# A change to a kernel

A Trainium2 kernel in Tile. Each change is traced through the code before it is run; then its result is given, and at the end why.

## The inputs

From the reference program:

~~~python
D_MODEL = 1024
BATCH = 1
SEQ = 1024
DEPTH = 1
ML_H = 4
ML_HD = D_MODEL // 8
ML_W = ML_H * ML_HD
ML_CONV = 4
ML_CHUNK = 64
ATT_H = 8
ATT_KV = 2
ATT_HD = 64
ATT_W = ATT_H * ATT_HD
WINDOW = 128
ATT_BLOCK = WINDOW
ROPE_THETA = 10000.0
MIX_W = ML_W + ATT_W
IN_COLS = 4 * ML_W + 2 * ML_H + ATT_W + 2 * ATT_KV * ATT_HD
D_FF = 2816
FFN_CONV = 3
N_MOD = 6
RMS_EPS = 1e-6
kernel_name = "hybrid_mlstm_swa_convffn_layer"
_drawn_inputs = setup_inputs
def setup_inputs(seed: int = 0) -> dict:
    key = jax.random.key(seed)
    ks = jax.random.split(key, 24)
    f32 = jnp.float32
    nrm = lambda k, shp, s: jax.random.normal(k, shp, f32) * s
    gain = lambda k, shp: 1.0 + 0.05 * jax.random.normal(k, shp, f32)
    L = DEPTH
    f_bias = jnp.linspace(3.0, 6.0, ML_H, dtype=f32)[None, :] + nrm(ks[7], (L, ML_H), 0.1)
    return {
        "x": nrm(ks[0], (BATCH, SEQ, D_MODEL), 1.0),
        "c": nrm(ks[1], (BATCH, D_MODEL), 1.0),
        "w_ada": nrm(ks[2], (L, D_MODEL, N_MOD * D_MODEL), 0.5 * D_MODEL ** -0.5),
        "b_ada": nrm(ks[3], (L, N_MOD * D_MODEL), 0.02),
        "pre_mix_g": gain(ks[4], (L, D_MODEL)),
        "w_in": nrm(ks[5], (L, D_MODEL, IN_COLS), D_MODEL ** -0.5),
        "ml_conv_w": nrm(ks[6], (L, ML_CONV, 2 * ML_W), ML_CONV ** -0.5),
        "ml_conv_b": nrm(ks[8], (L, 2 * ML_W), 0.02),
        "ml_i_b": nrm(ks[9], (L, ML_H), 0.1),
        "ml_f_b": f_bias,
        "ml_norm_g": gain(ks[10], (L, ML_H, ML_HD)),
        "attn_sinks": nrm(ks[11], (L, ATT_H), 1.0),
        "attn_norm_g": gain(ks[12], (L, ATT_W)),
        "w_out": nrm(ks[13], (L, MIX_W, D_MODEL), MIX_W ** -0.5),
        "post_mix_g": gain(ks[14], (L, D_MODEL)),
        "pre_ffn_g": gain(ks[15], (L, D_MODEL)),
        "w_up": nrm(ks[16], (L, D_MODEL, 2 * D_FF), D_MODEL ** -0.5),
        "ffn_conv_w": nrm(ks[17], (L, FFN_CONV, 2 * D_FF), FFN_CONV ** -0.5),
        "ffn_conv_b": nrm(ks[18], (L, 2 * D_FF), 0.02),
        "w_down": nrm(ks[19], (L, D_FF, D_MODEL), D_FF ** -0.5),
        "post_ffn_g": gain(ks[20], (L, D_MODEL)),
    }
def setup_inputs(seed=0):
    import zlib
    import numpy as np
    out = dict(_drawn_inputs(seed))
    spreads = {}
    factors = {'pre_mix_g': 3.941,
     'ml_conv_b': 64.0,
     'ml_i_b': 200.0,
     'ml_norm_g': 7.908,
     'attn_sinks': 22.9,
     'attn_norm_g': 4.366,
     'post_mix_g': 4.058,
     'pre_ffn_g': 2.942,
     'ffn_conv_b': 7.449,
     'post_ffn_g': 4.208}
    for name, (base, spread) in spreads.items():
        noise = np.random.default_rng([zlib.crc32(name.encode()), seed]).standard_normal(out[name].shape)
        drawn = base * np.exp(spread * noise) if base else spread * noise
        out[name] = __import__('jax').numpy.asarray(drawn.astype(out[name].dtype))
    for name, factor in factors.items():
        out[name] = (out[name] * factor).astype(out[name].dtype)
    return out
~~~

## The kernel

This version passes the check below. Parts that the changes do not touch are left out, as marked.

~~~python
import math
from contextlib import ExitStack
import numpy as np
import concourse.bass as bass
import concourse.tile as tile
from concourse import mybir
from concourse._compat import with_exitstack
F32 = mybir.dt.float32
F32R = mybir.dt.float32r
AF = mybir.ActivationFunctionType
ALU = mybir.AluOpType
AX = mybir.AxisListType
PSUM = bass.MemoryType.PSUM
DRAM = bass.MemoryType.DRAM
P = 128
D = 1024
S = 1024
NB = S // P
KD = D // P
ML_H = 4
HD = 128
ATT_H = 8
DFF = 2816
NFF = DFF // P
EPS = 1e-6
NEG = -1e30
C_BADA = 0
C_PREMIX = C_BADA + 48
C_PREFFN = C_PREMIX + 8
C_POSTMIX = C_PREFFN + 8
C_POSTFFN = C_POSTMIX + 8
C_MIXG = C_POSTFFN + 8
C_MLCW = C_MIXG + 8
C_MLCB = C_MLCW + 32
C_FCW = C_MLCB + 8
C_FCB = C_FCW + 3 * 2 * NFF
NCOL = C_FCB + 2 * NFF
K_ID = 0
K_COS = K_ID + 128
K_SIN = K_COS + 256
NCONST = K_SIN + 256
VG = 264
VW = HD + 2
ATT0 = ML_H * VW
MIXC = ATT0 + 512
@with_exitstack
def layer_kernel(
    ctx: ExitStack,
    tc: tile.TileContext,
    x: bass.AP,
    xt: bass.AP,
    w_ada: bass.AP,
    c: bass.AP,
    w_vg: bass.AP,
    w_in: bass.AP,
    w_out: bass.AP,
    w_up: bass.AP,
    w_down: bass.AP,
    cols: bass.AP,
    rows: bass.AP,
    consts: bass.AP,
    out: bass.AP,
    dbg=None,
):
    nc = tc.nc
    V, A, G, T = nc.vector, nc.scalar, nc.gpsimd, nc.tensor
    def f(ap):
        return ap.bitcast(F32)
    def bc(ap, axis, shape):
        return ap.unsqueeze(axis).to_broadcast(shape)
    def split(hi, lo, src, eng=V):
        return A.copy(hi, src), eng.tensor_tensor(lo, src, f(hi), op=ALU.subtract)
    def mm3(ps, lh, ll, rh, rl, first, last):
        T.matmul(ps, lh, rh, start=first, stop=False)
        T.matmul(ps, lh, rl, start=False, stop=False)
        return T.matmul(ps, ll, rh, start=False, stop=last)
    def rstd_of(dst, ssq, n):
        G.tensor_scalar(dst, ssq, 1.0 / n, EPS, op0=ALU.mult, op1=ALU.add)
        G.tensor_tensor(dst, dst, neghalf[:, : dst.shape[1]], op=ALU.pow)
    cp = ctx.enter_context(tc.tile_pool(name="const", bufs=1))
    drp = ctx.enter_context(tc.tile_pool(name="scratch", bufs=1, space=DRAM))
    ident = cp.tile([P, P], F32, name="ident")
    cv = cp.tile([P, NCOL], F32, name="cv")
    rw = cp.tile([P, 16], F32, name="rw")
    ones = cp.tile([P, P], F32, name="ones")
    neghalf = cp.tile([P, 8], F32, name="neghalf")
    mod = cp.tile([P, 48], F32, name="mod")
    gains = cp.tile([P, 4, 8], F32, name="gains")
    nsink = cp.tile([P, 8], F32, name="nsink")
    g_mix, g_ffn, p_mix, p_ffn = (gains[:, i, :] for i in range(4))
    g_dram = drp.tile([2, D], F32, name="g_dram")
    u_dram = drp.tile([2, 32, P], F32, name="u_dram")
    x1_dram = drp.tile([S, D], F32, name="x1_dram")
    hp = ctx.enter_context(tc.tile_pool(name="hT", bufs=1))
    mixp = ctx.enter_context(tc.tile_pool(name="mix", bufs=1))
    wp = ctx.enter_context(tc.tile_pool(name="w", bufs=1))
    px = ctx.enter_context(tc.tile_pool(name="psum_x", bufs=1, space=PSUM))
    adap = tc.alloc_tile_pool(name="ada", bufs=1, side="right")
    py = tc.alloc_tile_pool(name="psum_y", bufs=1, space=PSUM)
    mm = lambda name: px.tile([P, 512], F32, tag="mm", bufs=2, name=name)
    pB = lambda name: px.tile([P, 512], F32, tag="B", bufs=2, name=name)
    pA = lambda name: py.tile([P, 512], F32, tag="A", bufs=2, name=name)
    pC = lambda name: py.tile([P, 512], F32, tag="C", bufs=2, name=name)
    def block_tile(b, name):
        return mixp.tile([P, MIXC], F32, tag=f"mix{b}", name=name)
    def transposed_pair(i, name):
        return tuple(hp.tile([P, KD, 512], F32R, tag=f"{part}{i}", name=f"{name}{part}{i}") for part in ("hi", "lo"))
    def w_raw(name):
        return wp.tile([P, 4 * VG], F32, tag="raw", bufs=3, name=name)
    def w_pair(name):
        return tuple(wp.tile([P, 4 * VG], F32R, tag=part, bufs=3, name=f"{name}{part}") for part in ("hi", "lo"))
    rests = {}
    def w_unit(src, w, name, engs=(V,), dst=None):
        raw = w_raw(f"{name}raw")
        nc.sync.dma_start(raw[:, :w], src)
        hi, lo = (dst or w_pair)(name)
        n = w // len(engs)
        for i, eng in enumerate(engs):
            s = slice(i * n, (i + 1) * n)
            rests[name] = split(hi[:, s], lo[:, s], raw[:, s], eng)[1]
        return hi, lo
    cb = adap.tile([P, D], F32, name="cb")
    ubk = adap.tile([P, 4 + S], F32, name="ubk")
    yp = tc.alloc_tile_pool(name="first_qk", bufs=1, side="right")
    ap0 = tc.alloc_tile_pool(name="start", bufs=1, side="right")
    xT = ap0.tile([P, KD, S], F32, name="xT")
    ch8, th8 = (ap0.tile([KD, P], F32, name=n) for n in ("ch8", "th8"))
    eps = ap0.tile([P, 1], F32, name="eps")
    V.memset(ones, 1.0)
    V.memset(neghalf, -0.5)
    V.memset(eps, EPS)
    def ada_load(j, w):
        nc.sync.dma_start(w, w_ada[j * P : (j + 1) * P, :])
        return w
    def ada_sum(j, w):
        return V.scalar_tensor_tensor(w, w, 0.5, cb, op0=ALU.mult, op1=ALU.mult, accum_out=mod[:, j : j + 1])
    def behind(dma, mm_):
        tc.add_manual_dep(dma.ins, mm_.ins.name, mybir.DependencyInfo(mybir.DependencyClass.Sync, mybir.DependencyReason.DATA), reason="load in step")
    def order(later, earlier):
        tc.add_manual_dep(later.ins, earlier.ins.name, mybir.DependencyInfo(mybir.DependencyClass.NoSync, mybir.DependencyReason.DATA), reason="order")
    def mod_shift(part, k0, k1):
        s = slice(8 * part + k0, 8 * part + k1)
        V.tensor_tensor(mod[:, s], mod[:, s], cv[:, C_BADA + 8 * part + k0 : C_BADA + 8 * part + k1], op=ALU.add)
    def mod_gain(dst, part, base, k0, k1, plus):
        mod_shift(part, k0, k1)
        V.scalar_tensor_tensor(
            dst[:, k0:k1], mod[:, 8 * part + k0 : 8 * part + k1], plus,
            cv[:, base + k0 : base + k1], op0=ALU.add, op1=ALU.mult,
        )
    units = []
    NU = 22
    def ensure(n):
        while len(units) < min(n, NU):
            u = len(units)
            if u in (4, 5):
                units.append(w_unit(w_vg[u - 4], 4 * VG, f"w{u}"))
            else:
                units.append(w_unit(w_in[u if u < 4 else u - 2], 1024, f"w{u}"))
    front = tc.manual_schedule()
    front.__enter__()
    hT = [transposed_pair(i, "hT") for i in range(2)]
    ssq = cp.tile([P, NB], F32, name="ssq")
    rst = cp.tile([P, NB], F32, name="rst")
    gb = cp.tile([P, KD], F32, name="gb")
    sqs = [block_tile(i, f"sq{i}")[:, :D] for i in (0, 1, 3)]
    acc = block_tile(2, "acc")[:, :D]
    def x_load(k):
        nc.sync.dma_start(xT[:, k, :], xt[k * P : (k + 1) * P, :])
    def ada_tile(k, i, j):
        if k % 4 == 0:
            return ap0.tile([P, D], F32, tag=f"w{i}", name=f"ada{j}")
        return block_tile((4, 6, 0)[k % 4 - 1] + i, f"ada{j}")[:, :D]
    adas = {}
    def ada_pair(k, which=(0, 1)):
        for i in which:
            j = (8 + k, k)[i]
            adas[j] = ada_load(j, ada_tile(k, i, j))
    first = []
    def first_load(u, i):
        if len(first) <= u:
            raw = w_raw(f"w{u}raw")
            units.append(w_pair(f"w{u}"))
            first.append((raw, *units[u]))
        c = slice(512 * i, 512 * (i + 1))
        nc.sync.dma_start(first[u][0][:, c], w_in[u][:, c])
    def first_split(u, i):
        raw, hi, lo = (t[:, 512 * i : 512 * (i + 1)] for t in first[u])
        return lambda: A.copy(hi, raw), lambda: V.tensor_tensor(lo, raw, f(hi), op=ALU.subtract)
    nc.scalar.dma_start(ch8, c.rearrange("o (k m) -> (o k) m", k=KD))
    x_load(0)
    nc.sync.dma_start(ident, consts[:, K_ID : K_ID + P])
    for k in range(1, KD):
        x_load(k)
    ada_pair(0, (0,))
    nc.sync.dma_start(cv, cols)
    ada_pair(0, (1,))
    first_load(0, 0)
    ada_pair(1, (0,))
    first_load(1, 0)
    ada_pair(1, (1,))
    first_load(0, 1)
    first_load(1, 1)
    ada_pair(2)
    nc.sync.dma_start(rw, rows.to_broadcast([P, 16]))
    def shift_gain(k):
        c = slice(k, k + 1)
        V.tensor_tensor(mod[:, c], mod[:, c], cv[:, C_BADA + k : C_BADA + k + 1], op=ALU.add)
        V.scalar_tensor_tensor(g_mix[:, c], mod[:, 8 + k : 9 + k], cv[:, C_PREMIX + k : C_PREMIX + k + 1], gb[:, c], op0=ALU.mult, op1=ALU.add)
    halves_ = [slice(512 * t, 512 * (t + 1)) for t in range(2)]
    def h_scale(k, ts, r):
        V.scalar_tensor_tensor(xT[:, k, ts], xT[:, k, ts], g_mix[:, k : k + 1], r, op0=ALU.mult, op1=ALU.mult)
    def h_part(k, t):
        hk = xT[:, k, halves_[t]]
        hi, lo = (part[:, k, :] for part in hT[t])
        sh = mod[:, k : k + 1]
        return (
            lambda: A.activation(hi, hk, AF.Identity, bias=sh),
            lambda: V.scalar_tensor_tensor(lo, hk, sh, f(hi), op0=ALU.add, op1=ALU.subtract),
        )
    def x_square(k, ts):
        A.activation((acc if k == 0 else sqs[k % 3])[:, ts], xT[:, k, ts], AF.Square)
    def x_add(k, ts):
        V.tensor_tensor(acc[:, ts], acc[:, ts], sqs[k % 3][:, ts], op=ALU.add)
    whole = slice(0, S)
    warm = pC("warm")
    x_square(0, whole)
    A.activation(th8, ch8, AF.Tanh, scale=0.5)
    V.scalar_tensor_tensor(ch8, th8, 1.0, ch8, op0=ALU.add, op1=ALU.mult)
    cbs = []
    for h in range(2):
        cbs.append((mm, pB)[h](f"cb{h}"))
        for i in range(4):
            k = 4 * h + i
            T.matmul(cbs[h][:, i * P : (i + 1) * P], ident[:KD, k : k + 1].to_broadcast([KD, P]), ch8, start=True, stop=True)
    for i in range(13):
        T.matmul(warm[:, :P], ones, ones, start=True, stop=True)
    x_square(1, whole)
    x_add(1, whole)
    for k in range(2, KD - 1):
        x_square(k, whole)
        x_add(k, whole)
        if k in (3, 4):
            h = k - 3
            A.copy(cb[:, 512 * h : 512 * (h + 1)], cbs[h])
    k = KD - 1
    for t in range(2):
        x_square(k, halves_[t])
    for t in range(2):
        x_add(k, halves_[t])
        pss = pA(f"ss{t}")
        bs = slice(4 * t, 4 * t + 4)
        for b in range(4 * t, 4 * t + 4):
            T.matmul(pss[:, b : b + 1], acc[:, b * P : (b + 1) * P], ones[:, 0:1], start=True, stop=True)
        A.activation(rst[:, bs], pss[:, bs], AF.Identity, bias=eps, scale=1.0 / D)
        G.tensor_tensor(rst[:, bs], rst[:, bs], neghalf[:, bs], op=ALU.pow)
    ada_pair(3)
    rbc = block_tile(3, "rbc")[:, :D]
    rbs = [p("rb") for p in (mm, pB)]
    for b in range(NB):
        T.matmul(rbs[b // 4][:, b % 4 * P : (b % 4 + 1) * P], rst[:, b : b + 1].to_broadcast([P, P]), ident, start=True, stop=True)
    for i in range(5):
        T.matmul(warm[:, :P], ones, ones, start=True, stop=True)
    V.scalar_tensor_tensor(gb, cv[:, C_BADA + 8 : C_BADA + 16], 1.0, cv[:, C_PREMIX : C_PREMIX + 8], op0=ALU.add, op1=ALU.mult)
    def ada_sums(k):
        for j in (8 + k, k):
            ada_sum(j, adas[j])
            yield
        shift_gain(k)
    for _ in ada_sums(0):
        pass
    second_sums = ada_sums(1)
    next(second_sums)
    w0, w1 = first_split(0, 0), first_split(1, 0)
    w0[0]()
    h0, h1 = h_part(0, 0), h_part(0, 1)
    h_scale(0, halves_[0], rbs[0])
    h0[0]()
    w0[1]()
    h0[1]()
    A.copy(rbc[:, :512], rbs[0])
    w1[0]()
    w1[1]()
    h_scale(0, halves_[1], rbs[1])
    h1[0]()
    h1[1]()
    A.copy(rbc[:, 512:], rbs[1])
    for _ in second_sums:
        pass
    def h_chunk(k):
        if k and k + 3 < KD:
            ada_pair(k + 3)
        sums = ada_sums(k + 2) if k + 2 < KD else iter(())
        if k + 1 < KD:
            h_scale(k + 1, whole, rbc)
            for t in range(2):
                cast, rest = h_part(k + 1, t)
                cast()
                next(sums, None)
                rest()
        next(sums, None)
        if k == 0:
            for u in range(2):
                for do in first_split(u, 1):
                    do()
        ensure({1: 3, 3: 4}.get(k, 0))
    ada_left = list(range(16, 48))
    def ada_bg(pool, after=None):
        j = ada_left.pop(0)
        did = ada_sum(j, ada_load(j, pool.tile([P, D], F32, tag="w", bufs=2, name=f"ada{j}")))
        if after is not None:
            order(did, after)
    ends = {}
    def token_group(u, n, evac):
        (h0, l0), (h1, l1) = units[u], units[u + 1]
        uh = [h0[:, : 4 * n].rearrange("p (k n) -> p k n", k=4), h1[:, : 4 * n].rearrange("p (k n) -> p k n", k=4)]
        ul = [l0[:, : 4 * n].rearrange("p (k n) -> p k n", k=4), l1[:, : 4 * n].rearrange("p (k n) -> p k n", k=4)]
        pairs = [(b, h) for p in (0, NB - 2) for h in range(2) for b in (p, p + 1)]
        todo = pairs[:4] + [(b, h) for b in range(2, NB - 2) for h in range(2)] + pairs[4:]
        tiles = {}
        for b, h in todo:
            hi, lo = hT[b // 4]
            ts = slice((b % 4) * P, (b % 4 + 1) * P)
            if b not in tiles:
                tiles[b] = mm(f"tg{u}_{b}")
            ps = tiles[b]
            for k in range(4 * h, 4 * h + 4):
                ends[u, b] = mm3(ps[:, :n], hi[:, k, ts], lo[:, k, ts], uh[h][:, k % 4, :], ul[h][:, k % 4, :], k == 0, k == KD - 1)
            if h:
                evac(b, ps)
    pkv = [p(f"kv{i}") for i in range(2) for p in (pA, pC)]
    pv = [p(f"v{i}") for i in range(2) for p in (mm, pB)]
    def passes(k):
        if k == 0:
            return [(n, b) for t in range(2) for n in range(2) for b in range(4 * t, 4 * t + 4)]
        return [(n, b) for n in ((0, 1) if k < KD - 1 else (1, 0)) for b in range(NB)]
    for k in range(KD):
        h_chunk(k)
        for n, b in passes(k):
                hi, lo = hT[b // 4]
                ts = slice((b % 4) * P, (b % 4 + 1) * P)
                uh, ul = (part[:, (k % 4) * 256 : (k % 4 + 1) * 256] for part in units[2 * (k // 4) + n])
                ps = (pkv, pv)[n][b // 2][:, 256 * (b % 2) : 256 * (b % 2 + 1)]
                mm3(ps, hi[:, k, ts], lo[:, k, ts], uh, ul, k == 0 and b % 2 == 0, k == KD - 1 and b % 2 == 1)
    V.tensor_scalar(nsink, rw[:, 8:16], -1.0, None, op0=ALU.mult)
    front.__exit__(None, None, None)
    ap0.release()
    mix = [block_tile(b, f"mix{b}") for b in range(NB)]
    vscale = 0.25 / math.sqrt(HD)
    def mix_v(b):
        return mix[b][:, :ATT0].rearrange("p (h v) -> p h v", h=ML_H)
    def mix_chunk(b, k):
        return mix_v(b)[:, k, :HD] if k < ML_H else mix[b][:, ATT0 + (k - ML_H) * P : ATT0 + (k - ML_H + 1) * P]
    ap_ = tc.alloc_tile_pool(name="att", bufs=1, side="right")
    khi = ap_.tile([P, S], F32R, name="khi")
    klo = ap_.tile([P, S], F32R, name="klo")
    vat = ap_.tile([P, NB, 2, 65], F32, name="vat")
    G.memset(vat[:, :, :, 64:65], 1.0)
    trig = ap_.tile([P, 2, NB, 32], F32, name="trig")
    nc.scalar.dma_start(trig.rearrange("p t b f -> p (t b f)"), consts[:, K_COS:])
    cos, sin = trig[:, 0], trig[:, 1]
    gates = cp.tile([P, 64], F32, name="gates")
    def rope(dst, src, b, nh):
        cb_ = cos[:, b, :].unsqueeze(1).unsqueeze(1).to_broadcast([P, nh, 2, 32])
        sb_ = sin[:, b, :].unsqueeze(1).to_broadcast([P, nh, 32])
        ta = ap_.tile([P, 256], F32, tag="ra", bufs=2, name=f"ra{b}_{nh}")
        tb = ap_.tile([P, 256], F32, tag="rb", bufs=2, name=f"rb{b}_{nh}")
        ta = ta[:, : nh * 64].rearrange("p (h t f) -> p h t f", h=nh, t=2)
        tb = tb[:, : nh * 64].rearrange("p (h t f) -> p h t f", h=nh, t=2)
        V.tensor_tensor(ta, src, cb_, op=ALU.mult)
        V.tensor_tensor(tb[:, :, 0, :], src[:, :, 1, :], sb_, op=ALU.mult)
        V.tensor_tensor(tb[:, :, 1, :], src[:, :, 0, :], sb_, op=ALU.mult)
        G.tensor_tensor(dst[:, :, 0, :], ta[:, :, 0, :], tb[:, :, 0, :], op=ALU.subtract)
        G.tensor_tensor(dst[:, :, 1, :], ta[:, :, 1, :], tb[:, :, 1, :], op=ALU.add)
    krs = {}
    def k_turn(b):
        ps = pkv[b // 2][:, 256 * (b % 2) : 256 * (b % 2 + 1)]
        kr = krs[b] = ap_.tile([P, 256], F32, tag="qr", bufs=2, name=f"kr{b}")
        rope(kr[:, :P].rearrange("p (h t f) -> p h t f", h=2, t=2),
             ps[:, :P].rearrange("p (h t f) -> p h t f", h=2, t=2), b, 2)
        A.copy(vat[:, b, :, :64], ps[:, P : 2 * P].rearrange("p (v d) -> p v d", v=2))
    def k_split(b):
        pk = pB(f"pk{b}")
        T.transpose(pk[:, :P], krs[b][:, :P], ident)
        ts = slice(b * P, (b + 1) * P)
        split(khi[:, ts], klo[:, ts], pk[:, :P])
    later = ap_.tile([P, P], F32, name="later")
    G.memset(later, 1.0)
    G.affine_select(later, later, pattern=[[1, P]], compare_op=ALU.is_ge, fill=0.0, base=-1, channel_multiplier=-1)
    rsta = cp.tile([P, NB], F32, name="rsta")
    marks = []
    def att_front(gi, b, ps):
        qr = ap_.tile([P, 256], F32, tag="qr", bufs=2, name=f"qr{gi}_{b}")
        rope(qr.rearrange("p (h t f) -> p h t f", h=4, t=2),
             ps[:, :256].rearrange("p (h t f) -> p h t f", h=4, t=2), b, 4)
        pq = pB(f"pq{gi}_{b}")
        for i in range(2):
            T.transpose(pq[:, i * P : (i + 1) * P], qr[:, i * P : (i + 1) * P], ident)
        qhi = ap_.tile([P, 256], F32R, tag="qhi", bufs=2, name=f"qhi{gi}_{b}")
        qlo = ap_.tile([P, 256], F32R, tag="qlo", bufs=2, name=f"qlo{gi}_{b}")
        A.activation(qhi, pq[:, :256], AF.Copy, scale=0.125)
        marks.append(V.scalar_tensor_tensor(qlo, pq[:, :256], 0.125, f(qhi), op0=ALU.mult, op1=ALU.subtract))
        ngm = ap_.tile([P, 4], F32, tag="ngm", bufs=3, name=f"ngm{gi}_{b}")
        mx = ap_.tile([P, 4], F32, tag="mx", bufs=3, name=f"mx{gi}_{b}")
        es = ap_.tile([P, 4], F32, tag="es", bufs=4, name=f"es{gi}_{b}")
        sinks = rw[:, 8:16].rearrange("p (v j) -> p j v", v=2)[:, 2 * gi : 2 * gi + 2, :]
        nsk = nsink.rearrange("p (v j) -> p j v", v=2)[:, 2 * gi : 2 * gi + 2, :]
        sm = ap_.tile([P, 4, P], F32, tag="sm", bufs=4, name=f"sm{gi}_{b}")
        kn = P if b == 0 else 2 * P
        ks = slice((b + 1) * P - kn, (b + 1) * P)
        pss = [pA(f"s{gi}_{b}_{v}")[:, : 2 * kn].rearrange("p (j k) -> p j k", j=2) for v in range(2)]
        for i in range(2):
            for n, (qt, kt) in enumerate(((qhi, khi), (qhi, klo), (qlo, khi))):
                for v in range(2):
                    r = slice(64 * v, 64 * v + 64)
                    T.matmul(pss[v][:, i, :], qt[r, i * P : (i + 1) * P], kt[r, ks], start=n == 0, stop=n == 2)
        smv = sm.rearrange("p (j v) k -> p v j k", v=2)
        for v in range(2):
            si = smv[:, v]
            if b == 0:
                A.copy(si, pss[v])
                G.affine_select(si, si, pattern=[[0, 2], [-1, P]], compare_op=ALU.is_ge, fill=NEG, base=0, channel_multiplier=1)
            else:
                A.copy(si, pss[v][:, :, P:])
                V.copy_predicated(si, bc(later.bitcast(mybir.dt.uint32), 1, [P, 2, P]), pss[v][:, :, :P])
        V.tensor_reduce(mx, sm, axis=AX.X, op=ALU.max)
        V.scalar_tensor_tensor(ngm.rearrange("p (j v) -> p j v", v=2), mx.rearrange("p (j v) -> p j v", v=2), -1.0, nsk, op0=ALU.mult, op1=ALU.min)
        for i in range(4):
            A.activation(sm[:, i, :], sm[:, i, :], AF.Exp, bias=ngm[:, i : i + 1])
        V.tensor_tensor(es.rearrange("p (j v) -> p j v", v=2), ngm.rearrange("p (j v) -> p j v", v=2), sinks, op=ALU.add)
        A.activation(es, es, AF.Exp)
        return sm, es
    def att_back(gi, b, sm, den):
        pt = pB(f"pt{gi}_{b}").rearrange("p (a b) -> p a b", a=4)
        for i in range(4):
            T.transpose(pt[:, i, :], sm[:, i, :], ident)
        pT = ap_.tile([P, 4, P], F32, tag="pT", bufs=4, name=f"pT{gi}_{b}")
        A.copy(pT, pt)
        pTs = [(pT, vat[:, max(b - 1, 0)])]
        if b:
            pN = ap_.tile([P, 4, P], F32, tag="pT", bufs=4, name=f"pN{gi}_{b}")
            G.affine_select(pN, pT, pattern=[[0, 4], [1, P]], compare_op=ALU.is_ge, fill=0.0, base=0, channel_multiplier=-1)
            G.affine_select(pT, pT, pattern=[[0, 4], [-1, P]], compare_op=ALU.is_ge, fill=0.0, base=-1, channel_multiplier=1)
            pTs.insert(0, (pN, vat[:, b]))
        po = pC(f"po{gi}_{b}")[:, :260].rearrange("p (j v d) -> p j v d", j=2, v=2)
        for i in range(4):
            for n, (pt_, va) in enumerate(pTs):
                T.matmul(po[:, i // 2, i % 2, :], pt_[:, i, :], va[:, i % 2, :], start=n == 0, stop=n == len(pTs) - 1)
        V.tensor_tensor(den.rearrange("p (j v) -> p j v", v=2), den.rearrange("p (j v) -> p j v", v=2), po[:, :, :, 64], op=ALU.add)
        V.reciprocal(den, den)
        V.tensor_tensor(
            mix[b][:, ATT0:].rearrange("p (v g j d) -> p g v j d", v=2, g=2, j=2)[:, gi],
            po.rearrange("p j v d -> p v j d")[:, :, :, :64],
            bc(den.rearrange("p (j v) -> p v j", v=2), 3, [P, 2, 2, 64]),
            op=ALU.mult,
        )
        if gi == 1:
            sq = ap_.tile([P, 4, P], F32, tag="sm", bufs=4, name=f"asq{b}")
            A.activation(sq.rearrange("p a b -> p (a b)"), mix[b][:, ATT0:], AF.Square, accum_out=ssq[:, b : b + 1])
            rstd_of(rsta[:, b : b + 1], ssq[:, b : b + 1], 512)
            G.tensor_scalar(mix[b][:, ATT0:], mix[b][:, ATT0:], rsta[:, b : b + 1], 0.0, op0=ALU.mult, op1=ALU.add)
    def v_evac(b, p, ps):
        A.activation(mix_v(b)[:, 2 * p : 2 * p + 2, :HD], ps.rearrange("p (h v) -> p h v", h=2), AF.Copy, scale=vscale)
    second = tc.manual_schedule(engines={mybir.EngineType.DVE})
    second.__enter__()
    ensure(6)
    for b in range(NB):
        v_evac(b, 1, pv[b // 2][:, 256 * (b % 2) : 256 * (b % 2 + 1)])
    def v_gates(b, ps):
        v_evac(b, 0, ps[:, :256])
        A.copy(gates.rearrange("p (g b) -> p g b", g=8)[:, :, b], ps[:, 256:264])
        if b + 2 < NB:
            k_turn(b + 2)
        k_split(b)
        if b == 6:
            ensure(8)
        ada_bg(ap_)
        if b == 3:
            ensure(7)
    for b in range(NB):
        G.memset(mix_v(b)[:, :, HD : HD + 1], vscale)
    k_turn(0)
    k_turn(1)
    token_group(4, VG, v_gates)
    V.tensor_tensor(gates.rearrange("p (g b) -> p g b", g=8), gates.rearrange("p (g b) -> p g b", g=8), bc(rw[:, 0:8], 2, [P, 8, NB]), op=ALU.add)
    ensure(8)
    second.__exit__(None, None, None)
    rows_ = []
    def att_group(u, gi):
        pending = []
        def ev(b, ps):
            pending.append((gi, b, *att_front(gi, b, ps)))
            for _ in range(1 + gi):
                ada_bg(ap_, marks[-1])
            if len(pending) > 2:
                att_back(*pending.pop(0))
            if gi == 1 and b == 3:
                rows_.extend(gates_rows())
            if gi == 1 and b == 7:
                gates_columns(*rows_)
        token_group(u, 256, ev)
# ... lines 501 to 503 left out
    gcol = cp.tile([P, 4, 32], F32, name="gcol")
    gt_ = yp.tile([P, D], F32, tag="yk", name="gate_rows")
    R = 32
# ... lines 507 to 513 left out
    A.activation(tA, tA, AF.Exp)
    V.tensor_scalar(tB, tA, 2.0, None, op0=ALU.add)
    V.reciprocal(tB, tB)
    V.tensor_tensor(tA, tA, tB, op=ALU.mult)
    V.tensor_tensor(tB, tA, tA, op=ALU.mult)
    V.tensor_scalar(tC, tB, 1.0 / 17.0, None, op0=ALU.mult)
    for n in (15, 13, 11, 9, 7, 5, 3):
        V.scalar_tensor_tensor(tC, tC, 1.0 / n, tB, op0=ALU.add, op1=ALU.mult)
    V.scalar_tensor_tensor(tC, tC, 1.0, tA, op0=ALU.add, op1=ALU.mult)
    V.tensor_scalar(tA, gf_, 0.0, None, op0=ALU.min)
    V.scalar_tensor_tensor(tC, tC, -2.0, tA, op0=ALU.mult, op1=ALU.add)
    def gates_rows():
        pg = pC("pg")
        order(T.transpose(pg[:32, 0:P], gi_, ident), ends[8, 3])
        T.transpose(pg[:32, P : 2 * P], tC, ident)
# ... lines 529 to 535 left out
        V.tensor_copy(arow, pg[:R, P : 2 * P])
        V.tensor_tensor_scan(brow, ones[:R, :], arow, 0.0, op0=ALU.mult, op1=ALU.add)
        V.tensor_tensor(arow, irow, brow, op=ALU.subtract)
        V.tensor_tensor_scan(crow, arow, arow, NEG, op0=ALU.max, op1=ALU.max)
# ... lines 540 to 568 left out
    def gates_columns(arow, frow, wrow, t1, t2, t3, mprev):
        pg2 = pC("pg2")
        for i, r in enumerate((arow, frow, wrow)):
            turned = T.transpose(pg2[:, 32 * i : 32 * i + 32], r, ident[:R, :R])
            if i == 0:
                order(turned, ends[8, 7])
        V.tensor_scalar(t2, ident[:R, :R], t1[:, 0:1], None, op0=ALU.mult)
        T.matmul(pg2[:, 96:128], ones[:R, :], t2, start=True, stop=True)
        V.tensor_copy(gcol, pg2[:, 0:128].rearrange("p (a b) -> p a b", a=4))
    a_c, fl_c, ws_c, dec_c = (gcol[:, i, :] for i in range(4))
# ... lines 579 to 582 left out
    lp = tc.alloc_tile_pool(name="ml", bufs=1, side="right")
    def conv_chunk(u, ch, name):
# ... lines 585 to 588 left out
        if kind == "q":
            ub = wp.tile([P, 4 + S], F32, tag="ub", bufs=1, name=f"ub{name}")
        else:
            ub = ubk if h % 2 == 0 else lp.tile([P, 4 + S], F32, tag="ubk", name=f"ub{name}")
# ... lines 593 to 598 left out
        y = (yp, lp)[h % 2].tile([P, S], F32, tag=f"y{kind}", name=f"y{name}")
# ... lines 600 to 607 left out
    def ml_head(h, q, k):
        ub = lp.tile([P, 2, NB, P], F32, tag="U", bufs=2, name=f"U{h}")
# ... lines 610 to 614 left out
        sums = lp.tile([P, 8], F32, tag="sums", bufs=2, name=f"sums{h}")
        tmp = lp.tile([P, 8], F32, tag="mtmp", bufs=2, name=f"mtmp{h}")
        Cst = None
        for g in range(2):
            cs = slice(8 * h + 4 * g, 8 * h + 4 * g + 4)
            us, es = (ub[:, i, 4 * g : 4 * g + 4, :] for i in range(2))
            dm = lp.tile([P, 4, P], F32, tag="dm", bufs=2, name=f"dm{h}_{g}")
# ... lines 622 to 624 left out
            qw = lp.tile([P, 4, P], F32, tag="qw", bufs=2, name=f"qw{h}_{g}")
# ... lines 626 to 632 left out
            sq = lp.tile([P, 4, P], F32, tag="sq", bufs=2, name=f"sq{h}_{g}")
            V.tensor_tensor(sq, pS.rearrange("p (a b) -> p a b", a=4), dm, op=ALU.mult)
            kw = lp.tile([P, 4, P], F32, tag="kw", bufs=2, name=f"kw{h}_{g}")
            V.tensor_tensor(kw, pK.rearrange("p (a b) -> p a b", a=4), bc(ws_c[:, cs], 2, [P, 4, P]), op=ALU.mult)
            for i in range(4):
                b = 4 * g + i
                v = mix_v(b)[:, h, : HD + 1]
                tot = pC(f"tot{h}_{b}")
                T.matmul(tot[:, : HD + 1], sq[:, i, :], v, start=True, stop=b == 0)
                if b > 0:
                    T.matmul(tot[:, : HD + 1], qw[:, i, :], Cst, start=False, stop=True)
                if b < NB - 1:
                    st = pB(f"st{h}_{b}")
                    T.matmul(st[:, : HD + 1], kw[:, i, :], v, start=True, stop=True)
                    Cn = lp.tile([P, 130], F32, tag="C", bufs=3, name=f"C{h}_{b}")
# ... lines 648 to 655 left out
                jk = lp.tile([P, P], F32, tag="jk", bufs=1, name=f"jk{h}_{b}")
                A.activation(jk, tot[:, :HD], AF.Square, accum_out=sums[:, b : b + 1])
            gs = slice(4 * g, 4 * g + 4)
            tm, sm = tmp[:, gs], sums[:, gs]
            V.tensor_tensor(tm, tm, fl_c[:, cs], op=ALU.max)
            V.reciprocal(tm, tm)
# ... lines 662 to 667 left out
    def o_group(u, p):
        def ev(b, ps):
            g3 = ps[:, :256].rearrange("p (h v) -> p h v", h=2)
            A.activation(g3, g3, AF.Tanh, scale=0.5)
            ms = mix_v(b)[:, 2 * p : 2 * p + 2, :HD]
            V.scalar_tensor_tensor(ms, g3, 1.0, ms, op0=ALU.add, op1=ALU.mult)
        token_group(u, 256, ev)
# ... lines 675 to 687 left out
    op = tc.alloc_tile_pool(name="wout", bufs=1, side="right")
# ... lines 689 to 694 left out
    prow = op.tile([8, 2, P], F32, name="prow")
# ... lines 696 to 700 left out
    def row_broadcast(i, name, after=None):
        t = wp.tile([P, 4 + S], F32, tag="ub", name=name)[:, :D]
        dma = nc.sync.dma_start(t, g_dram[i : i + 1, :].to_broadcast([P, D]))
        if after is not None:
            behind(dma, after)
        return t
# ... lines 707 to 711 left out
    for k in range(KD):
        raw = w_raw(f"woraw{k}")
        nc.sync.dma_start(raw[:, :D], w_out[k * P : (k + 1) * P, :])
        wo.append([op.tile([P, D], F32R, name=f"wo{part}{k}") for part in ("hi", "lo")])
        split(*wo[k], raw[:, :D], G if k % 2 == 0 else V)
    o_group(u + 2, 1)
    py = tc.alloc_tile_pool(name="psum_z", bufs=1, space=PSUM)
    pU = lambda name: py.tile([P, D], F32, tag="u", bufs=2, name=name)
    halves = [slice(512 * h, 512 * (h + 1)) for h in range(2)]
    ssb = cp.tile([P, 2, NB], F32, name="ssb")
    rsb = cp.tile([P, 2, NB], F32, name="rsb")
    def pair_tile(pool, tag, name):
        return pool.tile([P, 2, 4, 512], F32R, tag=tag, name=name)
    A11, A12 = pair_tile(hp, "hi0", "A11"), pair_tile(hp, "lo0", "A12")
    F = [hp.tile([P, KD, 512], F32, tag=tag, name=f"F{i}") for i, tag in enumerate(("hi1", "lo1"))]
# ... lines 727 to 739 left out
    EARLY = 4
# ... lines 741 to 745 left out
    def w_slot(n, name):
# ... lines 747 to 750 left out
        else:
            i = (n - 2 * EARLY - 5) % 7
            if i in (1, 3, 5, 6):
                if "l" not in wslots:
                    wslots["l"] = hp.tile([P, 4, 2, 512], F32R, tag="lo1", name="wl")
                return wslots["l"][:, (1, 3, 5, 6).index(i)]
            tag = "hi"
        return wp.tile([P, 4 * VG], F32R, tag=tag, bufs=3, name=name)[:, :D].rearrange("p (a b) -> p a b", a=2)
    def up_raw(j, v, when=0):
        if (j, v, when) not in raws:
            raws[j, v, when] = w_raw(f"fu{j}_{v}_{when}")[:, :D]
            nc.sync.dma_start(raws[j, v, when], w_up[2 * j + v])
        return raws[j, v, when]
    def up_tees(j):
        if j not in tees:
            g, v = up_raw(j, 0), up_raw(j, 1)
            t12, t34 = (mixp.tile([P, MIXC], F32, tag=f"mix{3 + i}", name=f"T{j}_{i}") for i in range(2))
            t = [t12[:, :512], t12[:, 512:D], t34[:, :512], t34[:, 512:D]]
            b11, b21, b12, b22 = g[:, :512], g[:, 512:], v[:, :512], v[:, 512:]
            V.tensor_tensor(t[0], b12, b11, op=ALU.subtract)
            V.tensor_tensor(t[1], b22, t[0], op=ALU.subtract)
            V.tensor_tensor(t[2], b22, b12, op=ALU.subtract)
            V.tensor_tensor(t[3], b21, t[1], op=ALU.subtract)
            tees[j] = t
        return tees[j]
# ... lines 776 to 790 left out
    def half_tiles(tag, name):
        t = mixp.tile([P, MIXC], F32, tag=tag, name=name)
        return t[:, :512], t[:, 512:D]
    PAIR = (("mix1", "mix2"), ("mix5", "mix6"), ("mix3", "mix4"), ("mix1", "mix2"))
    def pair_sums(b):
        ts = slice(b * P, (b + 1) * P)
        f11, f12, f21, f22 = F[0][:, :4, ts], F[0][:, 4:, ts], F[1][:, :4, ts], F[1][:, 4:, ts]
        s1, s2, s3, s4 = (t.rearrange("p (a b) -> p a b", a=4) for i in PAIR[b] for t in half_tiles(i, f"s{i}_{b}"))
        V.tensor_tensor(s1, f21, f22, op=ALU.add)
        V.tensor_tensor(s2, s1, f11, op=ALU.subtract)
        V.tensor_tensor(s3, f11, f21, op=ALU.subtract)
        V.tensor_tensor(s4, f12, s2, op=ALU.subtract)
        return s1, s2, s3, s4
    def rstd(dst, ssq):
        V.tensor_scalar(dst, ssq, 1.0 / D, EPS, op0=ALU.mult, op1=ALU.add)
        G.tensor_tensor(dst, dst, neghalf[:, :1], op=ALU.pow)
    sums = []
    mts = [mix_t(0)]
    for b in range(NB):
# ... lines 810 to 831 left out
        t = block_tile(m, f"tn{b}")[:, :D]
        V.tensor_scalar(t, xb, rsb[:, 1, b : b + 1], None, op0=ALU.mult)
        ts = slice((b % 4) * P, (b % 4 + 1) * P)
        for h in range(2):
# ... lines 836 to 849 left out
        if 4 <= b < 7:
            sums.append(pair_sums(b - 4))
    op.release()
    py.release()
    pd = tc.alloc_tile_pool(name="psum_d", bufs=1, space=PSUM)
    pD = lambda name: pd.tile([P, 512], F32, tag="d", bufs=4, name=name)
    sp = tc.alloc_tile_pool(name="sums", bufs=1, side="right")
    S1, S2, S3, S4 = (pair_tile(sp, f"S{i}", f"S{i}") for i in (1, 2, 3, 4))
    def pair_split(b):
        ts = slice(b * P, (b + 1) * P)
        for s, dst in zip(sums[b], (S1, S2, S3, S4)):
            cast, rest = split(dst[:, 0, :, ts], dst[:, 1, :, ts], s)
            if b == 0:
                order(cast, splits[2 * EARLY - 1][0])
                order(rest, splits[2 * EARLY - 1][1])
    left = {1: A11, 2: A12, 3: S4, 5: S1, 6: S2, 7: S3}
    hist = []
    def up_product(ps, j, i, first, last):
        fensure(flat.index((j, i)) + 6)
        w, a = wq[j, i], left[i]
        for k in range(4):
            ks = slice(k * P, (k + 1) * P)
            st, en = first and k == 0, last and k == 3
            T.matmul(ps, w[:, 0, ks], a[:, 0, k, :], start=st, stop=False, skip_group_check=True)
            T.matmul(ps, w[:, 0, ks], a[:, 1, k, :], start=False, stop=False, skip_group_check=True)
            ends = T.matmul(ps, w[:, 1, ks], a[:, 0, k, :], start=False, stop=en, skip_group_check=True)
        hist.append(ends)
    def conv3(src, ch, t):
        w = lambda i: cv[:, C_FCW + 3 * ch + i : C_FCW + 3 * ch + i + 1]
        A.activation(t, src, AF.Identity, bias=cv[:, C_FCB + ch : C_FCB + ch + 1], scale=w(2))
        for tap in (1, 0):
            sh = 2 - tap
            V.scalar_tensor_tensor(t[:, sh:], src[:, : S - sh], w(tap), t[:, sh:], op0=ALU.mult, op1=ALU.add)
    NP = 11
    a_dram = drp.tile([7, NP, P, 512], F32, name="a_dram")
    PLANE = {1: 0, 7: 1, 2: 2, 4: 3, 5: 4, 6: 5, 3: 6}
    aT = {}
    def ff_tile(tag, name):
        pool, kw = (wp, dict(bufs=1)) if tag == "ub" else (wp, dict(bufs=3)) if tag == "lo" else (mixp, {})
        n = {"ub": 4 + S, "lo": 4 * VG}.get(tag, MIXC)
        return pool.tile([P, n], F32, tag=tag, name=name, **kw)[:, :D]
    gate_c = {}
    def up_early(j):
        ps = pB(f"e{j}")
        ug = ff_tile(("mix0", "ub", "lo", "lo")[j], f"ug{j}")
        up_product(ps, j, 1, True, True)
        A.copy(ug[:, 512:], ps)
        up_product(ps, j, 2, False, True)
        A.copy(ug[:, :512], ps)
        gate_c[j] = ug
# ... lines 900 to 946 left out
    for b in range(3):
        pair_split(b)
    sums.append(pair_sums(3))
    pair_split(3)
    left[4] = pair_tile(hp, "hi1", "A22")
# ... lines 952 to 956 left out
    dp = tc.alloc_tile_pool(name="down", bufs=1, side="right")
    STREAM = AHEAD = 5
    rb = {}
    HOME = {5: "hi0", 6: "hi0", 7: "lo0", 8: "lo0", 0: "hi1", 1: "hi1"}
    def resident(r):
        if r not in rb:
            if r in HOME:
                mates = [q for q in HOME if HOME[q] == HOME[r]]
                t = hp.tile([P, 2, 4, 512], F32, tag=HOME[r], name=f"rb{r}")
                rb.update({q: t[:, n] for n, q in enumerate(mates)})
            else:
                rb[r] = dp.tile([P, 4, 512], F32, name=f"rb{r}")
        return rb[r]
    def w_quarter(dst, r, q):
        c = 2 * r + q // 2
        behind(nc.sync.dma_start(dst, w_down[c * P : (c + 1) * P, halves[q % 2]]), hist[-9 if len(uq) < 2 else -6 if len(uq) < AHEAD else -1])
    units = [(i, r) for i in (1, 2, 6, 5, 7, 3, 4) for r in range(NP)]
    uq, araw = {}, {}
    def d_slot(name):
        n = len(uq) * 2 + (name[0] == "B")
        i = n % 10
        if i >= 6:
            return wslots["l"][:, i - 6]
        return wp.tile([P, 4 * VG], F32R, tag=("hi", "lo")[i % 2], bufs=3, name=name)[:, :D].rearrange("p (a b) -> p a b", a=2)
# ... lines 981 to 1018 left out
    def densure(n):
        for at in range(len(uq), min(n, len(units))):
            i, r = units[at]
            a, w = d_source(i, r)
            pair = []
            for part, src in (("A", a), ("B", w)):
                t = d_slot(f"{part}{i}_{r}")
                split(t[:, 0], t[:, 1], src)
                pair.append(t)
            uq[i, r] = pair
    def d_unit(ps, i, r, first, last, tbs):
        a, w = uq[i, r]
        for tb in tbs:
            ts = slice(tb * P, (tb + 1) * P)
            T.matmul(ps[tb], a[:, 0, ts], w[:, 0], start=first and r == 0, stop=False, skip_group_check=True)
            T.matmul(ps[tb], a[:, 0, ts], w[:, 1], start=False, stop=False, skip_group_check=True)
            ends = T.matmul(ps[tb], a[:, 1, ts], w[:, 0], start=False, stop=last and r == NP - 1, skip_group_check=True)
        hist.append(ends)
    def d_product(ps, i, first, n=NP):
        for r in range(n):
            densure(units.index((i, r)) + AHEAD)
            d_unit(ps, i, r, first, True, range(4))
    def d_banks(name):
        return [mm(f"{name}0"), pB(f"{name}1")] + [pD(f"{name}{i}") for i in (2, 3)]
    in_order = tc.manual_schedule(engines={mybir.EngineType.DVE})
    in_order.__enter__()
    X = d_banks("dx")
# ... lines 1046 to 1049 left out
    Z = d_banks("dz")
    d_product(Z, 2, True)
    y0 = [dp.tile([P, D], F32, name=f"y0_{tb}") for tb in range(4)]
    c22 = [dp.tile([P, 512], F32, name=f"c22_{tb}") for tb in range(4)]
    for tb in range(4):
        V.tensor_tensor(y0[tb][:, :512], sn[tb], Z[tb], op=ALU.add)
    Y = Z
# ... lines 1057 to 1066 left out
    for tb in range(4):
        V.tensor_tensor(c22[tb], s5[tb], X[tb], op=ALU.add)
        A.activation(s5[tb], c22[tb], AF.Square, accum_out=ssb[:, 1, 4 + tb : 5 + tb])
        V.tensor_scalar(ssb[:, 1, 4 + tb : 5 + tb], ssb[:, 1, 4 + tb : 5 + tb], D * EPS, None, op0=ALU.add)
        V.tensor_tensor(c22[tb], c22[tb], g2b[:, 512:], op=ALU.mult)
        x1s.append(ff_tile(f"mix{4 + tb}", f"x1_{tb}"))
        behind(nc.sync.dma_start(x1s[tb], x1_dram[tb * P : (tb + 1) * P, :]), hist[-1])
    d_product(Y, 3, False)
    for tb in range(4):
        V.tensor_tensor(y0[tb][:, 512:], sn[tb], Y[tb], op=ALU.add)
    in_order.__exit__(None, None, None)
    TAIL = 4
    d_product(X, 4, False, NP - TAIL)
# ... lines 1080 to 1111 left out
def _constants():
    k = np.zeros((P, NCONST), np.float32)
    k[:, K_ID : K_ID + P] = np.eye(P, dtype=np.float32)
    half = 32
    inv = (10000.0 ** (-np.arange(half) / half)).astype(np.float32)
    ang = np.arange(S, dtype=np.float32)[:, None] * inv[None, :]
    for base, fn in ((K_COS, np.cos), (K_SIN, np.sin)):
        t = fn(ang.astype(np.float64)).astype(np.float32).reshape(NB, P, half)
        k[:, base : base + NB * half] = t.transpose(1, 0, 2).reshape(P, NB * half)
    return k
def _columns(v):
    return v.reshape(-1, P).T
def _layout(inputs):
# ... lines 1125 to 1132 left out
    pair = [half_units(np.concatenate([ka, va], axis=1)), half_units(vm[:, 256:])]
    parts = [w[i : i + 1] for i in range(2) for w in pair]
    parts += [half_units(qa[:, :256]), half_units(qa[:, 256:])]
    for h in range(ML_H):
        parts.append(chunk_unit(qk[:, 128 * h : 128 * h + 128]))
        parts.append(chunk_unit(qk[:, 512 + 128 * h : 512 + 128 * h + 128]))
    for p in range(2):
        parts.append(half_units(om[:, 256 * p : 256 * p + 256]))
    w_up = g["w_up"][0].reshape(KD, P, 2, NFF, P).transpose(3, 2, 1, 0, 4).reshape(2 * NFF, P, D)
    cv = np.concatenate(
# ... lines 1143 to 1156 left out
    )
    rows = np.concatenate([g["ml_i_b"][0], g["ml_f_b"][0], g["attn_sinks"][0]])[None, :]
    return {
        "x": g["x"].reshape(S, D),
# ... lines 1161 to 1163 left out
        "w_vg": w_vg,
        "w_in": np.concatenate(parts, axis=0),
        "w_out": g["w_out"][0],
        "w_up": w_up,
# ... lines 1168 to 1172 left out
def kernel(**inputs):
# ... lines 1174 to 1177 left out
    for name, a in _layout(inputs).items():
        a = np.ascontiguousarray(a)
        arrays[f"in_{name}_dram"] = a
        args.append(nc.dram_tensor(f"in_{name}_dram", a.shape, mybir.dt.from_np(a.dtype), kind="ExternalInput").ap())
    args.append(nc.dram_tensor("out_dram", (S, D), F32, kind="ExternalOutput").ap())
# ... lines 1183 to 1187 left out
~~~

## The check

Each version is built for the chip and then run in the instruction-level simulator with its race detector on. The run must end, and the outputs must be finite and agree with the reference within bounds. A version can fail by a data race, a semaphore race, a deadlock, NaN or inf, wrong values, a read of memory that it has not written, or a refusal by the build. The simulator fills memory that was never written with NaN and refuses most reads of bytes that still belong to an earlier tile. Tile gives a tile its slot at its first write; tiles of one tag take their slots in the order in which the code first writes them, while other ready work may be reordered; a deadlock over slots is found when the kernel is built.

## Change 1, to the kernel above

~~~diff
--- before.py
+++ after.py
@@ -222,7 +222,6 @@
     def x_add(k, ts):
         V.tensor_tensor(acc[:, ts], acc[:, ts], sqs[k % 3][:, ts], op=ALU.add)
     whole = slice(0, S)
-    warm = pC("warm")
     x_square(0, whole)
     A.activation(th8, ch8, AF.Tanh, scale=0.5)
     V.scalar_tensor_tensor(ch8, th8, 1.0, ch8, op0=ALU.add, op1=ALU.mult)
@@ -232,8 +231,6 @@
         for i in range(4):
             k = 4 * h + i
             T.matmul(cbs[h][:, i * P : (i + 1) * P], ident[:KD, k : k + 1].to_broadcast([KD, P]), ch8, start=True, stop=True)
-    for i in range(13):
-        T.matmul(warm[:, :P], ones, ones, start=True, stop=True)
     x_square(1, whole)
     x_add(1, whole)
     for k in range(2, KD - 1):
@@ -258,8 +255,6 @@
     rbs = [p("rb") for p in (mm, pB)]
     for b in range(NB):
         T.matmul(rbs[b // 4][:, b % 4 * P : (b % 4 + 1) * P], rst[:, b : b + 1].to_broadcast([P, P]), ident, start=True, stop=True)
-    for i in range(5):
-        T.matmul(warm[:, :P], ones, ones, start=True, stop=True)
     V.scalar_tensor_tensor(gb, cv[:, C_BADA + 8 : C_BADA + 16], 1.0, cv[:, C_PREMIX : C_PREMIX + 8], op0=ALU.add, op1=ALU.mult)
     def ada_sums(k):
         for j in (8 + k, k):
@@ -292,10 +287,11 @@
         sums = ada_sums(k + 2) if k + 2 < KD else iter(())
         if k + 1 < KD:
             h_scale(k + 1, whole, rbc)
-            for t in range(2):
-                cast, rest = h_part(k + 1, t)
+            parts = [h_part(k + 1, t) for t in range(2)]
+            for cast, _ in parts:
                 cast()
-                next(sums, None)
+            next(sums, None)
+            for _, rest in parts:
                 rest()
         next(sums, None)
         if k == 0:
~~~

### Trace

1. The diff, hunk by hunk.
 - Hunk 1 removes `warm = pC("warm")`, a tile of tag "C" (bufs=2) in `psum_y`.
 - Hunk 2 removes 13 matmuls into `warm[:, :P]`.
 - Hunk 3 removes 5 more of them after the `rbs` matmuls.
 - Hunk 4 reorders `h_chunk`: both `h_part` pairs are built first, then two casts on ScalarE, one `next(sums, None)`, then two rests on VectorE. The second `next` inside the loop is gone; the `next(sums, None)` after it stays.

2. Does anything read `warm`? The printed uses are the tile call and the two matmul loops. Nothing evacuates it, and no `order` or `behind` names it. The matmuls read `ones`, which VectorE still memsets; `ones[:, 0:1]` in the `pss` matmuls remains a tracked read. No data is lost.

3. Slots of tag C. Before: warm, then `pkv[1]` = pC("kv0") and `pkv[3]` = pC("kv1"). With two slots, kv1 had to take warm's slot after its release. After: kv0 and kv1 take both free slots. Later C tiles (`po`, `pg`, `pg2`, `tot`) follow as before, with one fewer predecessor. Demand falls, so no slot wait is added.

4. Do PSUM written-bits depend on warm? The kv accumulation uses `start` at `k == 0 and b % 2 == 0` only; the odd b half, columns 256 to 511 of the same bank, starts with start=False and relies on bits cleared by the even b start. For pair b=0,1 at k=0, `passes(0)` yields b=0 then b=1 for each n, so the start precedes. That start clears the whole 2 KiB bank over the written quadrants, whatever warm left there. The result is independent of warm.

5. The generator in hunk 4. `ada_sums(k)` runs `ada_sum(8+k)`, yields, runs `ada_sum(k)`, yields, then `shift_gain(k)` and stops. Thus three `next` calls are needed to reach `shift_gain`. Before, `h_chunk` made two in the loop and one after: three in total. After, it makes one in the middle and one at the end: two in total. Does something else exhaust the generator?

6. First trip, k=0: `sums = ada_sums(2)`. `h_scale(1, whole, rbc)` uses `g_mix[:, 1:2]`, written by the fully drained `second_sums`. The first `next` writes `mod[:, 10]`; the second writes `mod[:, 2]` and suspends at the second yield. `sums` is local to `h_chunk`, and no further line advances it. On return the generator is discarded, and `shift_gain(2)` never executes. Closing a suspended generator does not run the statement after the loop.

7. Second trip, k=1: `h_scale(2, whole, rbc)` reads `g_mix[:, 2:3]`. g_mix is `gains[:, 0, :]`, a tile in the const pool. Does another line write column 2 before that? The printed writers of g_mix are in `shift_gain` alone; `mod_gain` takes a `dst`, but no printed call precedes the front loop. `V.memset` covers ones, neghalf and eps, not gains. Columns 0 and 1 are written by the drained generators, column 2 is not. The tile `gains` already has its slot from column 0's write, so the tile exists, but those bytes hold no written value.

8. Middle trip, k=3: `ada_sums(5)` also stops at its second yield, so column 5 is missing when k=4 scales chunk 5. Last trips: k=5 makes `ada_sums(7)`, equally cut; k=6 and k=7 use `iter(())`. Columns 2 to 7 of g_mix stay unwritten. `mod[:, 2:8]` also lacks its `C_BADA` bias, a finite error used as `sh`.

9. What does the read give? The simulator fills never-written memory with NaN. `h_scale` multiplies `xT[:, 2, :]` by `g_mix[:, 2:3]`, giving NaN in every element, then the hT hi and lo parts, and all K-accumulated products. Would it be reported as an uninitialised read or as NaN? The check's refusal is described for bytes that still belong to an earlier tile; `gains` sits in a bufs=1 const pool allocated near the start, with no earlier tile in its place. So the never-written fill is what VectorE picks up, and the NaN appears on the way, in the xT write.

10. The remaining reorder: both casts read `xT[:, k+1, half]` and write different hT halves; each rest reads its own `f(hi)`. Tracked dependencies order ScalarE before VectorE. Under the manual schedule, ScalarE's casts wait on `h_scale` alone, and VectorE's rests on the casts, so no cycle forms. `ada_pair(k + 3)` loads are still consumed by both sums, since two `next` calls run both `ada_sum` lines.

11. Forecast: the dropped third `next` leaves `g_mix` columns 2 to 7 unwritten on every schedule, and the first use is `h_scale(2, whole, rbc)`. The warm removal is harmless. The failure should first show as NaN out of that multiply; the nearest alternative label is a read of memory never written.

Verdict before the run: it produces NaN or inf (chance of passing: 2 in 100).

### Result

The version read memory that it had not written, or went out of bounds.

~~~text
RuntimeError: Attempt to read data for sbuf tensor gains_66 (id: 12) accessed memory that's uninitialized
~~~

## Trying a fix

Steps 5 to 7 found this fault: the read of `gains_66` that the message calls uninitialized fits `h_scale(2, whole, rbc)` taking `g_mix[:, 2:3]`, since `shift_gain(2)` never ran. A repair must supply the third advance of `sums` in each `h_chunk`, after both casts.

~~~diff
--- before.py
+++ after.py
@@ -294,4 +294,5 @@
             for _, rest in parts:
                 rest()
+            next(sums, None)
         next(sums, None)
         if k == 0:
~~~

Three advances per `h_chunk` again run both `ada_sum` lines and then `shift_gain`, for `k` from 0 to 5, so columns 2 to 7 of `g_mix` are written before the next trip scales with them. The casts stay grouped ahead of the rests. VectorE's order changes only among independent instructions, and the tile count of tag C falls by one. The remaining risk is a slot or queue cycle in the manually scheduled front, which looks small. Chance of passing: 92 in 100.

The patched version passed the check.

The run confirms that three advances of `sums` suffice; the patched version was not run on a chip. The patch cures the fault and keeps every hunk of the change. "in each `h_chunk`, after both casts" is too strict: trips `k` 6 and 7 hold an empty iterator, and any point before the next trip's `h_scale`, past both `ada_sum` advances, would serve. No run tested the removal of `warm` alone.

## Why change 1 failed

In Python, a statement after a generator's last `yield` runs only when one more advance arrives; `ada_sums` has two yields, so `shift_gain` needs a third. The kernel's own loop protected it: two `next(sums, None)` calls over `t` and one after.

The chip was not run: the code alone leaves columns 2 to 7 of `g_mix` without their gain and those of `mod` without their `C_BADA` bias, so results would be wrong.

The trace in hindsight. The trace found the right cause; its forecast outcome was wrong. Steps 5 to 7 decided it and hold.

Step 9 is false: "the never-written fill is what VectorE picks up". The simulator refused the read of `gains` as uninitialized; no NaN was reported. The stated check lists such a read as a failure of its own. Step 11 and the verdict put NaN first for the same reason, though step 11 names the actual result as the nearest alternative.

Step 10 says "ScalarE's casts wait on `h_scale` alone". The cast also reads `bias=sh`, a `mod` column written on VectorE, but that write comes before `h_scale` on VectorE, so the wait on `h_scale` covers it and no cycle follows.

Step 8's missing `mod` bias is real; the third advance in the patched version restores it, since `shift_gain` adds the bias too. The patched version passes without `warm`, in line with steps 2 to 4. No deciding step rested on left-out lines.

To carry over. When a change moves or removes `next` calls on a generator that carries kernel work, count the advances against its yields plus any statement after the last yield, and find who writes the next trip's operands. If that writer is skipped and nothing else has written those SBUF bytes, expect this simulator to refuse most such reads as uninitialized, as it did for `gains` here. If an earlier write through the same tile is there, as in the `mod` columns, the read goes through and takes a wrong value.
